# Tail of the rot90 kernel: the last output block is cut into two parts, with new reversal copies, transposes and stores

A Trainium2 kernel in Tile, reviewed for correctness before it was run.

## The reference

~~~python
import numpy as np
def setup_inputs():
    return {
        "x": np.random.randn(8192, 8192).astype(np.float32),
        "k": 1,
    }
def reference(x: np.ndarray, k: int) -> np.ndarray:
    return np.rot90(x, k)
import numpy as _np_drawn
_drawn = setup_inputs
def setup_inputs():
    _np_drawn.random.seed(146725708)
    return _drawn()
~~~

## The kernel before

This version passed the check below.

~~~python
import copy
import concourse.bass as bass
import concourse.tile as tile
from concourse import mybir
P = 128
R = 1024
T = R // P
W = 4096
G = 4
J = W // (G * P)
CH = G * P
F = G * R
SLOTS = T * J - 1
END = T // 2
H = 2
LAND = 2
OUTS = 3
LINE = 1024
HEAD = 224
def whole_reads(nc):
    for fn in nc.m.functions:
        for block in fn.blocks:
            for n, ins in enumerate(block.instructions):
                if not isinstance(ins, mybir.InstDMACopy):
                    continue
                src = ins.ins[0]
                ap = [list(d) for d in src.ap]
                if len(ap) == 3 and ap[2][0] == 1 and ap[1][0] == ap[2][1]:
                    ap = [ap[0], [1, 1], [1, ap[1][1] * ap[2][1]]]
                    block.instructions[n] = copy.replace(
                        ins,
                        ins=[copy.replace(src, ap=ap)],
                        ant_dge_precooked=False,
                    )
def slot(kk, t, j):
    at = t * J + j if kk % 2 == 0 else J + t + j * T
    return (at + kk // 2 * (J + 1)) % SLOTS
def kernel_body(tc: tile.TileContext, x: bass.AP, k: bass.AP, out: bass.AP):
    nc = tc.nc
    assert k == 1, f"only k=1 supported, got {k}"
    nc.at_finalize(whole_reads)
    N, M = x.shape
    dt = x.dtype
    macros = [(r0, c0) for r0 in range(0, N, R) for c0 in range(0, M, W)]
    KK = len(macros)
    n_out = KK * J
    n_load = KK * T
    assert T == J
    outs = [(kk, range(T), [j]) for kk in range(KK - 1) for j in range(J)]
    wide = T // END
    for t in range(0, T, END):
        for j in range(0, J, wide):
            outs.append((KK - 1, range(t, t + END), range(j, j + wide)))
    assert len(outs) == n_out
    order = [(kk, a, b) for kk in range(KK) for a in range(T) for b in range(J)]
    for i, (kk, t, j) in enumerate(order):
        if i >= SLOTS:
            pk, pj, pt = order[i - SLOTS]
            assert slot(kk, t, j) == slot(pk, pt, pj)
    with tc.tile_critical():
        head = nc.alloc_sbuf_tensor("head", [P, HEAD], dt)
        ident, scratch = head[:, :P], head[:, P : P + 1]
        bufs = [nc.alloc_sbuf_tensor(f"buf{i}", [P, F], dt) for i in range(LAND + OUTS)]
        ring = nc.alloc_sbuf_tensor("ring", [P, SLOTS * CH], dt)
        for b in bufs:
            assert nc.lookup_mloc(b).addr % LINE == 0
        ps = [
            nc.alloc_psum_tensor(f"ps{h}", [P, F // H], mybir.dt.float32)
            for h in range(H)
        ]
        s_id = nc.alloc_semaphore("s_id")
        s_land = [nc.alloc_semaphore(f"s_land{i}") for i in range(LAND + OUTS)]
        s_store = [nc.alloc_semaphore(f"s_store{i}") for i in range(LAND + OUTS)]
        s_rev = nc.alloc_semaphore("s_rev")
        s_first = nc.alloc_semaphore("s_first")
        s_half = nc.alloc_semaphore("s_half")
        s_ev = nc.alloc_semaphore("s_ev")
        def load_buf(m):
            if m < T:
                return m % (LAND + OUTS)
            return LAND + 2 if m == T else (m - T - 1) % LAND
        def out_buf(n):
            e = n - (n_out - J)
            if e < 0:
                return LAND + (n + 1) % OUTS
            ends = [load_buf(n_load - 2)]
            ends += [LAND + (n_out - J + i + 1) % OUTS for i in range(OUTS)]
            ends += [load_buf(n_load - 1)]
            return ends[e % len(ends)]
        pieces, rev = {}, {}
        done = 0
        for m in range(n_load):
            kk, t = divmod(m, T)
            got = []
            if m >= T:
                full = (s_half, H * (m - T + 1))
                first = (s_first, m - T + 2)
            else:
                full = None
                first = (s_first, 1) if t == T - 1 else None
            begin = wide if kk == KK - 1 else 1
            cuts = [0, begin, J - 1, J] if t == T - 1 else [0, J - 1, J]
            if m < T - 1:
                cuts = [0, J]
            for lo, hi in zip(cuts[:-1], cuts[1:]):
                got.append((lo, hi, first if hi == J else full if lo == 0 else None))
                done += 1
                for j in range(lo, hi):
                    rev[m, j] = done
            pieces[m] = got
        def runs(kk, t, lo, hi):
            at = [slot(kk, t, j) for j in range(lo, hi)]
            i = 0
            while i < len(at):
                n = 1
                step = at[i + 1] - at[i] if i + 1 < len(at) else 1
                if step > 0:
                    while i + n < len(at) and at[i + n] - at[i + n - 1] == step:
                        n += 1
                else:
                    step = 1
                yield lo + i, n, at[i], step
                i += n
        def load(e, m):
            r0, c0 = macros[m // T]
            b = load_buf(m)
            e.dma_start(
                out=bufs[b][:], in_=x[r0 + m % T * P : r0 + (m % T + 1) * P, c0 : c0 + W]
            ).then_inc(s_land[b], 16)
        def uses_before(n_or_m, buf):
            return sum(buf(i) == buf(n_or_m) for i in range(n_or_m))
        for m in range(LAND + OUTS):
            load(nc.sync, m)
        with nc.Block() as block:
            @block.gpsimd
            def _(e):
                e.memset(ident, 0.0).then_inc(s_id, 1)
                e.wait_ge(s_id, 1)
                e.affine_select(
                    out=ident,
                    in_=ident,
                    compare_op=mybir.AluOpType.not_equal,
                    fill=1.0,
                    base=0,
                    pattern=[[-1, P]],
                    channel_multiplier=1,
                ).then_inc(s_id, 1)
            @block.sync
            def _(e):
                for m in range(LAND + OUTS, n_load):
                    last = [i for i in range(m) if load_buf(i) == load_buf(m)]
                    e.wait_ge(s_rev, rev[last[-1], J - 1])
                    load(e, m)
                for b in range(LAND + OUTS):
                    n = sum(out_buf(i) == b for i in range(n_out))
                    if n:
                        e.wait_ge(s_store[b], 16 * n)
            @block.vector
            def _(e):
                for m in range(n_load):
                    kk, t = divmod(m, T)
                    b = load_buf(m)
                    a = bufs[b][:].rearrange("p (j c) -> p j c", c=CH)
                    e.wait_ge(s_land[b], 16 * (uses_before(m, load_buf) + 1))
                    for lo, hi, wait in pieces[m]:
                        if wait:
                            e.wait_ge(*wait)
                        for j, n, at, step in runs(kk, t, lo, hi):
                            v = ring[:, at * CH : (at + (n - 1) * step + 1) * CH]
                            i = e.tensor_copy(
                                out=bass.AP(
                                    tensor=v.tensor,
                                    offset=v.offset,
                                    ap=[v.ap[0], [step * CH, n], [1, CH]],
                                ),
                                in_=a[:, j : j + n, ::-1],
                            )
                        i.then_inc(s_rev, 1)
            @block.tensor
            def _(e):
                seen = {}
                def wait(sem, n):
                    if seen.get(sem, 0) < n:
                        seen[sem] = n
                        e.wait_ge(sem, n)
                e.wait_ge(s_id, 2)
                for n, (kk, ts, js) in enumerate(outs):
                    blocks = [(j, g) for j in reversed(js) for g in range(G)]
                    half = len(blocks) // H
                    rows = len(ts) * P
                    def transpose(t, b):
                        j, g = blocks[b]
                        if n:
                            wait(s_ev, H * (n - 1) + b // half + 1)
                        wait(s_rev, rev[kk * T + t, j])
                        at = slot(kk, t, j) * CH + g * P
                        f = b % half * rows + (t - ts[0]) * P
                        i = e.transpose(
                            ps[b // half][:, f : f + P], ring[:, at : at + P], ident
                        )
                        if t == ts[-1] and b % half == half - 1:
                            i.then_inc(s_half, 1)
                        elif t == ts[0] and b == len(blocks) - 1:
                            i.then_inc(s_first, 1)
                    order = [(t, b) for b in range(len(blocks)) for t in ts]
                    if js[0] == 0:
                        order.sort()
                    for t, b in order:
                        transpose(t, b)
            @block.scalar
            def _(e):
                e.wait_ge(s_id, 2)
                e.copy(scratch, ident[:, :1])
                for n, (kk, ts, js) in enumerate(outs):
                    r0, c0 = macros[kk]
                    rows = len(ts) * P
                    b = out_buf(n)
                    for h in range(H):
                        if h == 0:
                            stores = uses_before(n, out_buf)
                            loads = [i for i in range(n_load) if load_buf(i) == b]
                            if stores:
                                e.wait_ge(s_store[b], 16 * stores)
                            elif loads:
                                e.wait_ge(s_rev, rev[loads[-1], J - 1])
                        e.wait_ge(s_half, H * n + h + 1)
                        e.copy(
                            bufs[b][:, h * F // H : (h + 1) * F // H], ps[h][:]
                        ).then_inc(s_ev, 1)
                    top = M - c0 - (js[-1] + 1) * CH
                    e.wait_ge(s_ev, H * (n + 1))
                    e.dma_start(
                        out=out[
                            top : top + len(js) * CH, r0 + ts[0] * P : r0 + ts[0] * P + rows
                        ].rearrange("(g m) f -> m g f", m=P),
                        in_=bufs[b][:].rearrange("m (g f) -> m g f", f=rows),
                    ).then_inc(s_store[b], 16)
_INS = ['x', 'k']
_OUTS = [((8192, 8192), 'float32')]
_NUMBERS = {'k': 1}
def kernel(**inputs):
    import numpy as _np
    import concourse.bacc as _bacc
    import concourse.tile as _tile
    from concourse import mybir as _mybir
    from concourse.bass_utils import run_bass_kernel_spmd as _run
    nc = _bacc.Bacc("TRN2", target_bir_lowering=False, num_devices=1)
    arrays, args = {}, []
    for name in _INS:
        if name in _NUMBERS:
            args.append(_NUMBERS[name])
            continue
        a = _np.ascontiguousarray(inputs[name])
        if a.dtype.kind in "iu":
            a = a.astype(_np.int64)
        arrays[f"in_{name}_dram"] = a
        args.append(nc.dram_tensor(f"in_{name}_dram", a.shape, _mybir.dt.from_np(a.dtype), kind="ExternalInput").ap())
    for i, (shape, dtype) in enumerate(_OUTS):
        dt = _mybir.dt.from_np(_np.dtype(dtype))
        args.append(nc.dram_tensor(f"out_{i}_dram", shape, dt, kind="ExternalOutput").ap())
    with _tile.TileContext(nc) as tc:
        kernel_body(tc, *args)
    r = _run(nc, [arrays], core_ids=[0])
    got = tuple(r.results[0][f"out_{i}_dram"] for i in range(len(_OUTS)))
    return got[0]
~~~

## The change

The change shortens the tail of a 90-degree rotation of an 8192 by 8192 fp32 matrix. The last output block is split in two. The first part holds 448 rows of the final chunk as sixteen groups of 28 rows, evacuated on 64 partitions and stored from the sync queue by eight partition-strided DMAs. The second part holds the chunk beside it plus the remaining 64 rows, staged in a small `extra` tensor, and is stored from the scalar queue by two DMAs.

~~~diff
--- before.py
+++ after.py
@@ -14,10 +14,13 @@
 END = T // 2
 H = 2
 LAND = 2
 OUTS = 3
-LINE = 1024
-HEAD = 224
+FEW = 28
+SPLIT = 4
+EIGHTH = 32
+LINE = 256
+HEAD = 160
 def whole_reads(nc):
     for fn in nc.m.functions:
         for block in fn.blocks:
             for n, ins in enumerate(block.instructions):
@@ -51,8 +54,22 @@
     for t in range(0, T, END):
         for j in range(0, J, wide):
             outs.append((KK - 1, range(t, t + END), range(j, j + wide)))
     assert len(outs) == n_out
+    kk, ts, js = outs.pop()
+    ends = [js[-1], js[0]]
+    assert len(js) == 2 and END * P * H * G == F
+    few = [(ends[0], i * 2 * FEW, FEW) for i in range(H * G)]
+    rest = [(ends[0], H * G * 2 * FEW, CH - H * G * 2 * FEW)]
+    outs.append((kk, ts, js, [few[:G], few[G:]]))
+    outs.append((kk, ts, js, [[(ends[1], g * P, P) for g in range(G)], rest]))
+    n_out += 1
+    n_few = n_out - 2
+    def halves(n):
+        if len(outs[n]) == 4:
+            return outs[n][3]
+        blocks = [(j, g * P, P) for j in reversed(outs[n][2]) for g in range(G)]
+        return [blocks[: len(blocks) // H], blocks[len(blocks) // H :]]
     order = [(kk, a, b) for kk in range(KK) for a in range(T) for b in range(J)]
     for i, (kk, t, j) in enumerate(order):
         if i >= SLOTS:
             pk, pj, pt = order[i - SLOTS]
@@ -61,8 +78,9 @@
         head = nc.alloc_sbuf_tensor("head", [P, HEAD], dt)
         ident, scratch = head[:, :P], head[:, P : P + 1]
         bufs = [nc.alloc_sbuf_tensor(f"buf{i}", [P, F], dt) for i in range(LAND + OUTS)]
         ring = nc.alloc_sbuf_tensor("ring", [P, SLOTS * CH], dt)
+        extra = nc.alloc_sbuf_tensor("extra", [P, END * (CH - H * G * 2 * FEW)], dt)
         for b in bufs:
             assert nc.lookup_mloc(b).addr % LINE == 0
         ps = [
             nc.alloc_psum_tensor(f"ps{h}", [P, F // H], mybir.dt.float32)
@@ -74,18 +92,19 @@
         s_rev = nc.alloc_semaphore("s_rev")
         s_first = nc.alloc_semaphore("s_first")
         s_half = nc.alloc_semaphore("s_half")
         s_ev = nc.alloc_semaphore("s_ev")
+        s_few = nc.alloc_semaphore("s_few")
         def load_buf(m):
             if m < T:
                 return m % (LAND + OUTS)
             return LAND + 2 if m == T else (m - T - 1) % LAND
         def out_buf(n):
-            e = n - (n_out - J)
+            e = n - (KK * J - J)
             if e < 0:
                 return LAND + (n + 1) % OUTS
             ends = [load_buf(n_load - 2)]
-            ends += [LAND + (n_out - J + i + 1) % OUTS for i in range(OUTS)]
+            ends += [LAND + (KK * J - J + i + 1) % OUTS for i in range(OUTS)]
             ends += [load_buf(n_load - 1)]
             return ends[e % len(ends)]
         pieces, rev = {}, {}
         done = 0
@@ -150,10 +169,30 @@
                 for m in range(LAND + OUTS, n_load):
                     last = [i for i in range(m) if load_buf(i) == load_buf(m)]
                     e.wait_ge(s_rev, rev[last[-1], J - 1])
                     load(e, m)
+                kk, ts, js, _ = outs[n_few]
+                b = out_buf(n_few)
+                top = M - macros[kk][1] - (js[-1] + 1) * CH
+                left = macros[kk][0] + ts[0] * P
+                rows = len(ts) * P
+                e.wait_ge(s_ev, H * (n_few + 1))
+                for at in (0, EIGHTH):
+                    for d in range(SPLIT):
+                        first = top + at // EIGHTH * FEW + d
+                        e.dma_start(
+                            out=bass.AP(
+                                tensor=out.tensor,
+                                offset=out[first : first + 1, left : left + 1].offset,
+                                ap=[[SPLIT * M, FEW // SPLIT], [2 * FEW * M, H * G], [1, rows]],
+                            ),
+                            in_=bufs[b][at + d : at + FEW : SPLIT].rearrange(
+                                "m (g f) -> m g f", f=rows
+                            ),
+                        ).then_inc(s_few, 16)
+                e.wait_ge(s_few, 16 * 2 * SPLIT)
                 for b in range(LAND + OUTS):
-                    n = sum(out_buf(i) == b for i in range(n_out))
+                    n = sum(out_buf(i) == b and i != n_few for i in range(n_out))
                     if n:
                         e.wait_ge(s_store[b], 16 * n)
             @block.vector
             def _(e):
@@ -164,8 +203,23 @@
                     e.wait_ge(s_land[b], 16 * (uses_before(m, load_buf) + 1))
                     for lo, hi, wait in pieces[m]:
                         if wait:
                             e.wait_ge(*wait)
+                        if kk == KK - 1 and t >= END and lo == J - 1:
+                            v = ring[:, slot(kk, t, lo) * CH :][:, :CH]
+                            i = e.tensor_copy(
+                                out=v.rearrange("p (g c) -> p g c", c=EIGHTH)[:, :, :FEW],
+                                in_=a[:, lo, CH - H * G * 2 * FEW :].rearrange(
+                                    "p (g c) -> p g c", c=FEW
+                                )[:, ::-1, ::-1],
+                            )
+                            width = CH - H * G * 2 * FEW
+                            i = e.tensor_copy(
+                                out=extra[:, (t - END) * width : (t - END + 1) * width],
+                                in_=a[:, lo, width - 1 :: -1],
+                            )
+                            i.then_inc(s_rev, 1)
+                            continue
                         for j, n, at, step in runs(kk, t, lo, hi):
                             v = ring[:, at * CH : (at + (n - 1) * step + 1) * CH]
                             i = e.tensor_copy(
                                 out=bass.AP(
@@ -183,59 +237,79 @@
                     if seen.get(sem, 0) < n:
                         seen[sem] = n
                         e.wait_ge(sem, n)
                 e.wait_ge(s_id, 2)
-                for n, (kk, ts, js) in enumerate(outs):
-                    blocks = [(j, g) for j in reversed(js) for g in range(G)]
-                    half = len(blocks) // H
+                for n, (kk, ts, js, *_) in enumerate(outs):
+                    parts = halves(n)
                     rows = len(ts) * P
-                    def transpose(t, b):
-                        j, g = blocks[b]
+                    def transpose(t, h, b):
+                        j, off, width = parts[h][b]
                         if n:
-                            wait(s_ev, H * (n - 1) + b // half + 1)
+                            wait(s_ev, H * (n - 1) + h + 1)
                         wait(s_rev, rev[kk * T + t, j])
-                        at = slot(kk, t, j) * CH + g * P
-                        f = b % half * rows + (t - ts[0]) * P
-                        i = e.transpose(
-                            ps[b // half][:, f : f + P], ring[:, at : at + P], ident
-                        )
-                        if t == ts[-1] and b % half == half - 1:
+                        at = slot(kk, t, j) * CH + off
+                        f = b * rows + (t - ts[0]) * P
+                        v = ring[:, at : at + width]
+                        if n == n_few:
+                            width = 2 * EIGHTH
+                            at = slot(kk, t, j) * CH + b * width + h * G * width
+                            v = ring[:, at : at + width]
+                        elif n > n_few and h:
+                            at = (t - ts[0]) * width
+                            v = extra[:, at : at + width]
+                        i = e.transpose(ps[h][:width, f : f + P], v, ident)
+                        if t == ts[-1] and b == len(parts[h]) - 1:
                             i.then_inc(s_half, 1)
-                        elif t == ts[0] and b == len(blocks) - 1:
+                        elif t == ts[0] and h == H - 1 and b == len(parts[h]) - 1:
                             i.then_inc(s_first, 1)
-                    order = [(t, b) for b in range(len(blocks)) for t in ts]
+                    order = [
+                        (t, h, b) for h in range(H) for b in range(len(parts[h])) for t in ts
+                    ]
                     if js[0] == 0:
                         order.sort()
-                    for t, b in order:
-                        transpose(t, b)
+                    for t, h, b in order:
+                        transpose(t, h, b)
             @block.scalar
             def _(e):
                 e.wait_ge(s_id, 2)
                 e.copy(scratch, ident[:, :1])
-                for n, (kk, ts, js) in enumerate(outs):
+                for n, (kk, ts, js, *_) in enumerate(outs):
                     r0, c0 = macros[kk]
+                    parts = halves(n)
                     rows = len(ts) * P
                     b = out_buf(n)
                     for h in range(H):
                         if h == 0:
-                            stores = uses_before(n, out_buf)
+                            before = uses_before(n, out_buf)
                             loads = [i for i in range(n_load) if load_buf(i) == b]
-                            if stores:
-                                e.wait_ge(s_store[b], 16 * stores)
+                            if before:
+                                e.wait_ge(s_store[b], 16 * before)
                             elif loads:
                                 e.wait_ge(s_rev, rev[loads[-1], J - 1])
                         e.wait_ge(s_half, H * n + h + 1)
+                        width = 2 * EIGHTH if n == n_few else parts[h][0][2]
+                        f = len(parts[h]) * rows
                         e.copy(
-                            bufs[b][:, h * F // H : (h + 1) * F // H], ps[h][:]
+                            bufs[b][:width, h * F // H : h * F // H + f], ps[h][:width, :f]
                         ).then_inc(s_ev, 1)
+                    if n == n_few:
+                        continue
                     top = M - c0 - (js[-1] + 1) * CH
+                    col = r0 + ts[0] * P
                     e.wait_ge(s_ev, H * (n + 1))
-                    e.dma_start(
-                        out=out[
-                            top : top + len(js) * CH, r0 + ts[0] * P : r0 + ts[0] * P + rows
-                        ].rearrange("(g m) f -> m g f", m=P),
-                        in_=bufs[b][:].rearrange("m (g f) -> m g f", f=rows),
-                    ).then_inc(s_store[b], 16)
+                    stores = [(top, 0, F // rows, P)]
+                    if n > n_few:
+                        j, off, width = parts[1][0]
+                        stores = [(top + CH, 0, G, P), (top + off, G, 1, width)]
+                    for first, at, g, width in stores:
+                        e.dma_start(
+                            out=out[first : first + g * width, col : col + rows].rearrange(
+                                "(g m) f -> m g f", m=width
+                            ),
+                            in_=bufs[b][:width, at * rows : (at + g) * rows].rearrange(
+                                "m (g f) -> m g f", f=rows
+                            ),
+                        ).then_inc(s_store[b], 16)
 _INS = ['x', 'k']
 _OUTS = [((8192, 8192), 'float32')]
 _NUMBERS = {'k': 1}
 def kernel(**inputs):
~~~

## The check

The check is the build for the chip, then a run in the instruction-level simulator with its race detector on. The run must end, and the outputs must be finite and agree with the reference within bounds. The ways it can end:

A. it passes
B. a data race: two accesses to the same memory (SBUF, PSUM or DRAM) that nothing orders, a PSUM bank conflict among them
C. a semaphore race: a wait that different increments can meet, or an increment or clear that is not ordered with a wait and can change what the wait sees
D. deadlock or hang: instructions wait on each other for ever, whether the build finds the cycle, the simulator stops, or the run times out
E. NaN or inf turns up in an output or on the way
F. wrong values: finite, but they differ from the reference by more than the check allows
G. a read of memory that was never written or still holds another tile's data, or an access out of bounds
H. the build refuses the kernel: no space, an operand or instruction that the hardware rules do not allow, or a check of the builder such as low-precision accumulation
I. the chip stops the program with an error

## The review, before the run

**Constants.** T = J = 8, KK = 16 and n_load = 128. After the pop and two appends n_out = 129 and n_few = 127. `ends` in `out_buf` is [1, 3, 4, 2, 0], so outputs 120..128 use buffers 1, 3, 4, 2, 0, 1, 3, 4, 2. Output 127 takes buffer 4 and output 128 takes buffer 2.

**Store semaphores (least trusted).**
- Every output used to issue one store, so `16 * uses` was exact.
- Output 128 now issues two, from `stores = [(top + CH, 0, G, P), (top + off, G, 1, width)]`. Both end in `.then_inc(s_store[b], 16)` with b = 2.
- Buffer 2 is used by n = 2, 5, ..., 119 (40 times), by 123 and by 128.
- Before refilling it, scalar waits for 16 * 41 = 656, which is exact.
- The two last stores then run together and take the semaphore from 656 to 688.
- Sync's last wait uses `sum(out_buf(i) == b and i != n_few for i in range(n_out))`, which is 42, so it waits for 672.
- Either store, or a mix of per-engine increments from both, can reach 672. Nothing afterwards waits for 688.
- Sharing the scalar queue does not help. The Trainium skill, "DMA: Bandwidth & Descriptors", says completion is not FIFO per issuing engine, and that two in-flight DMAs on one semaphore can satisfy an intermediate wait early.
- The kernel can therefore reach its end with one output store unconfirmed. A detector that orders same-queue DMAs might accept this.

**s_few.** Eight DMAs add 16 each, and the only wait is `16 * 2 * SPLIT` = 128, the full total. Safe.

**s_ev.** Scalar adds two per output in order. Sync waits for 256, which covers both halves of output 127. PE waits for `H * (n - 1) + h + 1` before reusing a PSUM half. Scalar's `continue` comes after both increments. Safe.

**s_half, s_first, s_rev.** Each output still gives two s_half increments and one s_first; the one-block `rest` half fires at t = 7. Vector's largest waits are 240 and 121. The new vector branch increments s_rev once, after its second copy. Safe.

**Deadlock.** Sync's new wait follows all its loads, and output 128 does not depend on the sync stores. Safe.

**Buffer reuse.** Buffer 4 is refilled for output 127 after s_store[4] reaches 16 * 41, and nothing writes it later. `extra` is written once and read behind `rev[kk * T + t, j]` with j = 7. Ring slot reuse keeps the old `first` and `full` waits. Safe.

**Reversal and layout.** The first copy puts reversed element 28g + c at 32g + c. The second puts 448 + c into `extra`. A 64-wide transpose i gives partition c row 56i + c, and partition 32 + c row 56i + 28 + c. The DRAM pattern `[[SPLIT * M, 7], [2 * FEW * M, 8], [1, rows]]` gives first + 4m + 56i, which matches. Output rows 0..447, 448..511 and 512..1023 are disjoint, at columns 7680..8191. Safe.

**Stale columns.** The four padding columns per group hold finite stale data and are never stored. Safe.

**PSUM.** Each [64, 128] transpose stays within one 512-column bank, and scalar reads only written parts: `ps[h][:width, :f]` is 64 by 2048, then 128 by 2048 and 64 by 512. Safe.

**Space and operands.** head 640 + buffers 81920 + ring 129024 + extra 1024 = 212608 bytes, 768 more than before. The Trainium skill's "SBUF — State Buffer" gives about 208 KiB (212992) usable, so it is tight but fits, with some space used before `head`. Moving the buffers down 256 bytes keeps `LINE` = 256 satisfied. The partition step of 4 appears only as dim 0 of DMA sources. `whole_reads` keeps that dim and the element count. A small build risk remains.

**Numerics.** Copies and identity transposes only, as before.

The open suspicion is the 672 wait against two concurrent stores. No line closes it.

A 0.28, B 0.04, C 0.54, D 0.02, E 0.01, F 0.03, G 0.02, H 0.05, I 0.01

Forecast: C

## The result

The version failed with a semaphore race.

~~~text
SemaphoreRace: SP (I-332) waits for semaphore $108 s_store2 >= 672, which can be met by Activation (I-6461) (incremented it to 672) and also by Activation (I-6462) (incremented it to 688): on hardware the wait may pass after either.
~~~

## The repair

A later version passed the same check. Against the failing version:

~~~diff
--- before.py
+++ after.py
@@ -189,7 +189,7 @@
                                 "m (g f) -> m g f", f=rows
                             ),
                         ).then_inc(s_few, 16)
-                e.wait_ge(s_few, 16 * 2 * SPLIT)
+                e.wait_ge(s_few, 16 * (2 * SPLIT + 1))
                 for b in range(LAND + OUTS):
                     n = sum(out_buf(i) == b and i != n_few for i in range(n_out))
                     if n:
@@ -308,7 +308,7 @@
                             in_=bufs[b][:width, at * rows : (at + g) * rows].rearrange(
                                 "m (g f) -> m g f", f=rows
                             ),
-                        ).then_inc(s_store[b], 16)
+                        ).then_inc(s_few if g == 1 else s_store[b], 16)
 _INS = ['x', 'k']
 _OUTS = [((8192, 8192), 'float32')]
 _NUMBERS = {'k': 1}
~~~

## Which parts matter

Each of these was run through the same check:

- only the part of the repair at lines 192 to 192 (from `e.wait_ge(s_few, 16 * 2 * SPLIT)`) of the failing version: deadlocked ("DeadlockException: Deadlock detected! / simulate(): machine quiescent with 5 timeline(s) still parked — deadlock: /   core 0 I-330: parked on SemWait { wait: SyncWait { sync_type: semaphore, id: 115, ant_name: Some("s_few"), wait_mode: sem_ge_imm, wait_value: Some(144), wait_reg: None }, receive_overhead_ns: 0 }")
- only the part of the repair at lines 311 to 311 (from `).then_inc(s_store[b], 16)`) of the failing version: failed with a semaphore race ("SemaphoreRace: SP (I-330) waits for semaphore $115 s_few >= 128, which can be met by SP (I-319) (incremented it to 16), SP (I-320) (incremented it to 32), SP (I-321) (incremented it to 48), SP (I-322) (incremented it to 64), SP (I-323) (incremented it to 80), SP (I-324) (incremented it to 96), Activation (I-6462) (incremented it to 112), SP (I-325) (incremented it to 128) and also by SP (I-320) (incremented it to 32), SP (I-321) (incremented it to 48), SP (I-322) (incremented it to 64), SP (I-323) (incremented it to 80), SP (I-324) (incremented it to 96)")

## Why

**The fault.** Before the change each output issued one store, so the number of outputs in a buffer was also the number of increments of its `s_store`. The change gives the last output two stores: `stores = [(top + CH, 0, G, P), (top + off, G, 1, width)]`. Both finish with `).then_inc(s_store[b], 16)`. The closing waits on sync, one for each buffer, still count outputs: `n = sum(out_buf(i) == b and i != n_few for i in range(n_out))`, followed by `e.wait_ge(s_store[b], 16 * n)`.

**The arithmetic.** `ends` is [1, 3, 4, 2, 0], so output 128 (e = 8) takes buffer 2. That buffer also serves outputs 2, 5, ..., 119, which is 40 uses, and output 123. The total is 42 outputs but 43 stores.

Before filling buffer 2 for output 128, scalar waits for 16 * 41 = 656, which is every increment issued so far. It then starts both stores with no wait between them. They raise `s_store2` to 672 and then 688, while sync waits for 16 * 42 = 672.

The tool names these numbers: the wait `s_store2 >= 672` can be met by I-6461 (to 672) and also by I-6462 (to 688). In the run of line 311 alone, the only Activation increment of `s_few` is I-6462. With that edit only the store with `g == 1` goes there, so I-6462 is the store of the 64 `rest` rows.

**The repair.** It has two lines, and the runs show that both are needed.

- `).then_inc(s_few if g == 1 else s_store[b], 16)` moves the second store to `s_few`. Ordinary outputs have g = 4 and the other wide outputs g = 8, so only the `rest` store moves. `s_store2` now ends at 672, the full count that sync waits for.
- `e.wait_ge(s_few, 16 * (2 * SPLIT + 1))` raises the other wait to 144. That is the eight sync stores plus the moved one, again the full count.

With only line 311 changed, `s_few` can reach 144 while sync waits for 128. The same fault moves to the other semaphore, and the tool lists Activation's I-6462 among the increments that can meet that wait.

With only line 192 changed, sync first issues its eight DMAs on `s_few`, worth 128, and then parks at the wait for 144. In scalar's code the `rest` store still increments `s_store[b]`, so no instruction anywhere supplies the missing 16. This is a count that can never be reached, not a cycle of two waiters. The message shows I-330 on that wait; what the other four parked timelines wait for is not printed.

**Cure or silence.** The repair is a cure. Each closing wait now equals the sum of all increments of its semaphore, so the kernel waits for all of its stores.

**What has nothing to do with it.** The repaired version passes with the new reversal copies, `extra`, the 64-wide transposes, the partition-strided sync stores and the smaller `LINE` and `HEAD` untouched.

**Not settled.** Leaving both stores on `s_store[b]` and counting 43 for buffer 2, so that sync waits for 688, should also be exact (not run).

## On a chip

Harm is possible: the Trainium skill's "DMA: Bandwidth & Descriptors" says each of up to 16 DMA engines adds its own increment, that completion is not FIFO per issuing engine, and that two in-flight DMAs sharing a semaphore can fill an intermediate count early. Sync could then pass its wait on `s_store2`, and the waits on other buffers after it, while part of one or both of the two stores to `out` had not landed. No run on a chip is shown, and whether something after the kernel's last wait would still hold the result back is not shown either.

## The review in hindsight

The review was right, in the letter and in the place. The deciding step was to count increments and waits separately: 42 outputs in buffer 2 but 43 stores, "take the semaphore from 656 to 688", against a wait for 672. The tool later printed exactly 672 and 688 on `s_store2`.

It also did not accept the shared scalar queue as an ordering, and cited the skill page for that. Its remaining doubt on this point, "A detector that orders same-queue DMAs might accept this", concerned the checker; the run shows that this detector does not. Its list of safe points stands as far as this check shows, since the repaired version passes with none of those parts but `s_few` altered. It called `s_few` safe at 128, which is correct for the failing version; the total became 144 only when the repair moved a ninth store there.

## What to carry to other kernels

When a change splits one DMA into several, recount every wait on its semaphore in increments, not in loop trips or buffer uses. A wait below the total of increments that may be in flight can be met by different DMAs, even when one engine issues them all. If an increment is moved to another semaphore, recount the waits of both semaphores in the same edit: one half alone gave a race here, and the other half a deadlock.
